# A change to a kernel

A Trainium2 kernel in raw Bass. Each change is traced through the code before it is run; then its result is given, and at the end why.

## The inputs

From the reference program:

~~~python
D_MODEL = 1024
BATCH = 1
SEQ = 256
DEPTH = 1
CTX_LEN = 256
GRID_W = 64
D_MIX = D_MODEL
HEAD_DIM = 64
D_POOL = D_MIX // 4
D_RWKV = (D_MIX - D_POOL) // 2
D_HGRN = D_MIX - D_POOL - D_RWKV
POOL_WINDOWS = (2, 4, 8, 16)
N_POOL_GROUPS = len(POOL_WINDOWS)
POOL_GROUP = D_POOL // N_POOL_GROUPS
H_RWKV = D_RWKV // HEAD_DIM
H_HGRN = D_HGRN // HEAD_DIM
LORA_W = 64
LORA_A = 64
N_DIR = 2
HGRN_CHUNK = 32
D_RWKV_IN = 3 * D_RWKV + N_DIR * (LORA_W + LORA_A)
D_IN = D_POOL + D_RWKV_IN + 2 * D_HGRN + N_DIR * D_HGRN + D_MIX
ALPHA = float((2 * DEPTH) ** 0.25)
BETA = float((8 * DEPTH) ** -0.25)
LN_EPS = 1e-5
GN_EPS = 64e-5
RMS_EPS = 1e-6
DEPTH_2 = 2
SB_HEADS = 8
FOX_HEADS = 8
DSA_HEADS = 8
DSA_KV_HEADS = 2
DSA_GROUP = DSA_HEADS // DSA_KV_HEADS
IDX_HEADS = 4
IDX_DIM = 64
BRANCH_WIDTH = SB_HEADS * HEAD_DIM
N_BRANCH = 3
D_FF = 4 * D_MODEL
ROPE_THETA = 500000.0
ROT_DIM = HEAD_DIM // 4
Q_BLOCK = 128
TOPK_MAX = 256
NORM_EPS = 1e-6
COL_TOTAL = sum(COL_SIZES)
def setup_inputs(seed=0):
    out = dict(first_inputs(seed))
    for name, value in second_inputs(seed + 1).items():
        if name != "x":
            out[name + "_2"] = value
    return out
def setup_inputs(seed=0):
    import zlib
    import numpy as np
    out = dict(_drawn_inputs(seed))
    spreads = {}
    factors = {'rwkv_a0': 4.52,
     'rwkv_gn_g': 3.821,
     'rwkv_gn_b': 5.895,
     'hgrn_norm_g': 3.7,
     'g_final_2': 7.443,
     'pool_scale': 3.165}
    for name, (base, spread) in spreads.items():
        noise = np.random.default_rng([zlib.crc32(name.encode()), seed]).standard_normal(out[name].shape)
        drawn = base * np.exp(spread * noise) if base else spread * noise
        out[name] = jnp.asarray(drawn.astype(out[name].dtype))
    for name, factor in factors.items():
        out[name] = (out[name] * factor).astype(out[name].dtype)
    return out
~~~

## The kernel

This version passes the check below. Parts that the changes do not touch are left out, as marked.

~~~python
import collections
import math
from contextlib import ExitStack
import numpy as np
import concourse.bass as bass
from concourse import mybir
F32 = mybir.dt.float32
I32 = mybir.dt.int32
ALU = mybir.AluOpType
ACT = mybir.ActivationFunctionType
AX = mybir.AxisListType.X
P = 128
D = 1024
KT = D // P
T = 256
HALF = 64
MODC = 3 * D
N_RW = 384
JT = N_RW // P
# ... lines 20 to 26 left out
DECAY = float(np.exp(-0.5))
# ... lines 28 to 107 left out
class Banks:
    def __init__(self, sem, name, plan, loops=0, first=0, banks=NB):
        self.plan, self.loops, self.first, self.banks = plan, loops, first, banks
        self.filled = sem(name + "_filled")
        self.emptied = {"A": sem(name + "_emptied_act"), "D": sem(name + "_emptied_dve")}
# ... lines 113 to 116 left out
    def bank(self, g):
        return self.first + self.at[g] % self.banks
    def _full(self, g):
        return sum(1 for x, _ in self.plan[:self.at[g] + 1] if x)
# ... lines 121 to 125 left out
            sem, n = (self.filled, self.n_filled) if which == "P" else (self.emptied[which], self.n_emptied[which])
            eng.sem_inc(sem, n)
    def wait_filled(self, eng, g, it=0, before=0):
        n = self._full(g) + (0 if before or not self.loops else self.n_filled)
        eng.wait_ge(self.filled, it * self.n_filled + n)
# ... lines 131 to 135 left out
        k, before = self.at[g] - self.banks, 0
# ... lines 137 to 148 left out
class Pool:
    def __init__(self, sem, name, plan, first, banks):
        self.filled = sem(name + "_filled")
        self.emptied = {"A": sem(name + "_emptied_act"), "D": sem(name + "_emptied_dve")}
        self.first, self.at, self.fill, self.empty, self.before = first, {}, {}, {}, {}
# ... lines 154 to 162 left out
    def bank(self, g):
        return self.first + self.at[g]
    def wait_filled(self, eng, g):
        eng.wait_ge(self.filled, self.fill[g])
# ... lines 167 to 179 left out
def order_of_streams():
    turns, steps = list(TAIL), []
    for j in range(JT):
        more = j + 1 < JT
        turns += list("SSS" + "ILHIHILHIHILHIHL")
        if more:
            n = "N" if j else ""
            turns += list(f"IEQ{n}IEQ{n}IEQ{n}IEIEQ{n}EQ{n}IEQ{n}" + "CECHCHECHCHECHCHC" + "Y")
        else:
            turns += list("IQNIQNIQNIQNQNIQNIM" + "CMCMCMCMCMCMCMCM" + "YMNNMNMNNMMMMN")
    met = collections.Counter()
    for x in turns:
        n = len(GROUPS[x])
        steps.append((x, met[x] // n, met[x] % n))
        met[x] += 1
    for x in GROUPS:
        assert met[x] == (1 if x in "TM" else JT) * len(GROUPS[x]), (x, met[x])
    return steps
def run_streams(**streams):
    for x, _, _ in order_of_streams():
        next(streams[x])
    for x in streams.values():
        assert next(x, None) is None
PRODUCTS_FIRST = (1, 6, 7, 5, 2, 3, 4)
PRODUCTS_IN_STEPS = (PRODUCTS_FIRST[0:2], PRODUCTS_FIRST[2:4], PRODUCTS_FIRST[4:6], PRODUCTS_FIRST[6:7])
# ... lines 205 to 211 stand in the diff
          [(f"{x}{d}", e, 2) for d in range(2) for x, e in (("up", "D"), ("low", "A"))], [(f"t0{d}", "A", 1) for d in range(2)]],
    "L": [[(f"lk{d}", "D", 2)] for d in range(2)] + [[(f"akb{d}", "D", 2)] for d in range(2)],
    "I": [x for l in range(1, 7) for x in ([(f"i{l}{d}", "A", 1) for d in range(2)],
                                           [(f"{y}{l}{d}", "D", 1) for d in range(2) for y in ("xt" if l < 6 else "x")])],
    "C": [x for c in range(4) for x in ([(f"rhs{c}{d}", "A", 1) for d in range(2)],
                                        [(f"{y}{c}{d}", "A" if y == "u" else "D", 1) for y in ("us" if c < 3 else "u") for d in range(2)])],
    "Y": [[("y", "D", 1)]],
    "Q": [[], [], [("osq", "A", 1)], [], [], []],
    "N": [[("yc", "D", 1)], [], [("yvar", "A", 1)], [], [], []],
    "M": [[]] * 16,
    "H": [[("itok", "A", 2)], [("diag", "D", 2)], [("lev0", "D", 2)], [("ktok", "A", 1), ("lev1", "D", 2)], [("lev2", "D", 2)],
          [("state", "D", 1), ("lev3", "D", 2)], [("lev4", "D", 2)], [("lev5", "D", 2)], [("lev6", "D", 2)], [("cross", "A", 2)], [], [("o", "D", 1)]],
}
def pool_of(x, j, k):
    if x in "YN" and j == JT - 1:
        return "rwkv"
    if x == "S":
# ... lines 229 to 235 stand in the diff
              + [("colsA", "D"), ("colsB", "D"), ("modT", "D")] + [(f"u{t}", "D") for t in range(4)]
              + [(f"u_{m}", "D") for m in PRODUCTS_FIRST] + [(f"u{t}", "D") for t in range(8, 11)])
PLAN_TOKENS = [(f"xt{k}", "AD"[k % 2], 1) for k in range(KT)]
PLAN_READ = [("lnsum", "D"), ("lnvar", "A")]
# ... lines 240 to 248 left out
def plan_layer():
    p = [("ss1", "A", 1), ("qc0", "A", 1), ("qc1", "A", 1), ("kc", "A", 1), ("qi", "A", 1), ("vc", "A", 1), ("ki", "A", 1), ("wi", "D", 1),
         ("fl", "A", 1)]
    p += [("rqc0", "D", 1), ("rqc1", "D", 1), ("rkc", "D", 1), ("rqi", "D", 1), ("rki", "D", 1)]
    for x in HEAD_PARTS:
        if x == "va":
            p += [(f"dot{n}", "A", 2) for n in range(2)]
        p += [(f"{x}_{m}", "A" if m == 1 else "D", 1) for m in HEAD_PRODUCTS]
    for i in range(len(PAIRS) + 1):
        if i < len(PAIRS):
            p += [(f"z{i}", "A" if PAIRS[i][0] == "A" else "D", 2)]
            p += [(f"gl{i // 2}_{m}", "A" if m == 1 else "D", 1) for m in GATE_STEPS[i % 2][0]]
        if i:
            p += [(f"wT{i - 1}", "A", 2)]
# ... lines 263 to 272 left out
    def wait_filled(self, eng, g, l):
        Pool.wait_filled(self, eng, (g, l))
# ... lines 275 to 278 left out
    def bank(self, g, l):
        return Pool.bank(self, (g, l))
# ... lines 281 to 285 left out
def build(nc, a, out, first=True, second=True, dump=None):
    ctx = ExitStack()
    with ctx:
        sems = {}
        def sem(name):
            if name not in sems:
                sems[name] = ctx.enter_context(nc.semaphore(name))
            return sems[name]
        arena = ctx.enter_context(nc.sbuf_tensor("arena", [P, 207 * 256], F32))
# ... lines 295 to 315 left out
        def eps(x):
            return epsc[:, EPS.index(x):EPS.index(x) + 1]
        def cst(name):
            o, n, of_layers = CONST[name]
            return (const2 if of_layers else const)[:, o:o + n]
# ... lines 321 to 324 left out
        us = take(11 * 512, (11, 512))
# ... lines 326 to 330 left out
        rc = take(JT * 5, (JT, 5))
# ... lines 332 to 342 left out
        dmid, nmid, ecol = take(8, (2, 4)), take(8, (2, 4)), take(16, (2, 2, 4))
# ... lines 344 to 347 left out
        hz = take(6 * 512, (6, 512))
        safe = top[0]
        pl = take(2 * T, (2, T))
        kn, rn = take(512), take(512)
        bt = take(2 * T, (2, T))
        px = take(2 * 512, (2, 512))
# ... lines 354 to 378 left out
        sw, la, cl, km = [slots[1][:, n * 1024:(n + 1) * 1024].rearrange("p (d t) -> p d t", d=2) for n in range(4)]
        nd, n6, xh, xth = [slots[0][:, n * 1024:(n + 1) * 1024].rearrange("p (d u t) -> p d u t", d=2, t=HALF) for n in range(4)]
        xf, lkm = [slots[2][:, n * 2048:(n + 1) * 2048].rearrange("p (d u t) -> p d u t", d=2, t=P) for n in range(2)]
# ... lines 382 to 471 left out
        tl = Pool(sem, "tail", plan_of("tail"), 0, 4)
        rw = Pool(sem, "rwkv", plan_of("rwkv"), 0, 4)
        ep = Pool(sem, "prepare", plan_of("prepare"), 4, 2)
# ... lines 475 to 485 left out
        def bank(b, g, l=None):
            return psum[:, b.bank(g) if l is None else b.bank(g, l), :]
# ... lines 488 to 495 left out
        HALVES = [slice(0, HALF), slice(HALF, P)]
# ... lines 497 to 509 left out
            return w[:, 0:half, 0:T], w[:, 0:half, T:512], w[:, half:KT, 0:T], w[:, half:KT, T:512]
        def token_halves(x, n=P):
            return x[:, 0:half, 0:n], x[:, 0:half, n:2 * n], x[:, half:KT, 0:n], x[:, half:KT, n:2 * n]
        def head_quarters(x, dst):
# ... lines 514 to 519 stand in the diff
        block = ctx.enter_context(nc.Block())
        @block.sync
        def _(sp):
            sp.dma_start(const[:, 0:FIRST_CONST], a["const"][:, 0:FIRST_CONST]).then_inc(s_const, 16)
            for n, (w, c0, c1, s) in enumerate(FIRST):
                if USERS_BEFORE[n]:
                    sp.wait_ge(s_used, USERS_BEFORE[n])
                if n == 2:
                    for i, name in enumerate(("ctx", "x")):
                        sp.dma_start(x4[:, 2 * i:2 * i + 2, :], a[name][0].rearrange("(m p) d -> p m d", p=P)).then_inc(sem("x_landed"), 16)
                if n == 6:
                    sp.dma_start(const[:, FIRST_CONST:], a["const"][:, FIRST_CONST:]).then_inc(s_tables, 16)
                if n == 15:
                    ep.wait_filled(sp, f"btok1_{JT - 1}")
                    rw.wait_filled(sp, f"akb1_{JT - 1}")
                if n == 16:
                    rw.wait_emptied(sp, f"x61_{JT - 1}")
                k0 = 0
                if n == 0:
                    k0 = KT // 2
                    sp.dma_start(ring[:, s, 0:k0, 0:c1 - c0], rows_of(a[w][0], 0, k0, c0, c1)).then_inc(sem("first_half_landed"), 16)
                sp.dma_start(ring[:, s, k0:KT, 0:c1 - c0], rows_of(a[w][0], k0, KT, c0, c1)).then_inc(s_slot[s], 16)
            def chunk(l, i, pieces):
                n = len(FIRST) + i
                if l == 0 and i < SLOTS:
                    sp.wait_ge(s_used, USERS_BEFORE[n])
                    if i == 0:
                        rw.wait_emptied(sp, f"u31_{JT - 1}")
                        rw.wait_filled(sp, f"y_{JT - 1}")
                else:
                    before, end = divmod(l * LAYER_CHUNKS + i - SLOTS, LAYER_CHUNKS)
                    if CHUNK_ENDS[end]:
                        ly.wait_filled(sp, CHUNK_ENDS[end], before)
                    else:
                        sp.wait_ge(sem("down_read"), 6 * before + (end - 28 - (end > 31)) + 1)
                for dst, src in pieces:
                    sp.dma_start(dst, src).then_inc(s_slot[n % SLOTS], 16)
# ... lines 557 to 560 left out
            if second:
                for l in range(LAYERS):
                    for i, pieces in enumerate(LAYER_IN):
# ... lines 564 to 580 left out
                ly.wait_filled(sp, "up1", LAYERS - 1)
                sp.dma_start(gfb, a["g_final_2"].unsqueeze(0).to_broadcast([P, D])).then_inc(sem("final_gain_landed"), 16)
            if dump:
                sp.wait_ge(sem("finished"), 1)
                views = dict(vars_of())
                for name in dump:
                    sp.dma_start(a[name], views[name]).then_inc(s_out, 16)
                sp.wait_ge(s_out, 16 * len(dump))
            else:
                for m in range(2):
                    for n in range(2):
                        en.wait_emptied(sp, f"fin{m}{n}")
                        sp.dma_start(out[0, m * P:(m + 1) * P, n * 512:(n + 1) * 512], fin[:, m, n * 512:(n + 1) * 512]).then_inc(s_out, 16)
                sp.wait_ge(s_out, 64)
        @block.gpsimd
        def _(gp):
# ... lines 597 to 608 left out
            gp.drain()
# ... lines 610 to 613 left out
            if first:
# ... lines 615 to 618 left out
                gp.drain()
                gp.tensor_tensor(t2, x22, t1, ALU.subtract)
                gp.tensor_tensor(t3, x22, x12, ALU.subtract)
                gp.drain()
                gp.tensor_tensor(t4, t2, x21, ALU.subtract)
                gp.drain().then_inc(sem("first_tokens_summed"), 1)
                for i, n in enumerate(FIRST_BY_SEVEN):
# ... lines 626 to 629 left out
                    gp.drain()
                    gp.tensor_tensor(s2, s1, w11, ALU.subtract)
                    gp.tensor_tensor(w21, w11, w21, ALU.subtract)
                    gp.drain().then_inc(sem("first_weights_summed"), 1)
                    gp.tensor_tensor(s4, w12, s2, ALU.subtract)
                    gp.drain().then_inc(sem("first_weights_summed"), 1)
                gp.wait_ge(s_used, 15)
                for x in (lkm, akb, xf, acc):
                    gp.memset(x, 0.0)
                gp.drain().then_inc(sem("zeroed"), 1)
# ... lines 640 to 645 stand in the diff
                        ly.wait_emptied(gp, "br23", l - 1)
                    for i in range(len(HEAD_PARTS)):
                        n = len(FIRST) + 3 + i
# ... lines 649 to 654 left out
                        gp.drain()
                        gp.tensor_tensor(s2, s1, w11, ALU.subtract)
                        gp.tensor_tensor(w21, w11, w21, ALU.subtract)
                        gp.drain().then_inc(sem("head_weights_summed"), 1)
                        gp.tensor_tensor(s4, w12, s2, ALU.subtract)
                        gp.drain().then_inc(sem("head_weights_summed"), 1)
                    for c in range(GATES):
# ... lines 662 to 671 left out
                        gp.drain()
# ... lines 673 to 675 left out
                        gp.drain().then_inc(sem("gate_weights_summed"), 1)
# ... lines 677 to 682 left out
                        gp.drain().then_inc(sem("gate_weights_summed"), 1)
        def norm_sum(pe, take_bank, b, g, ready, l):
            v = take_bank(b, g, l)
            for k in range(KT):
                pe.wait_ge(sem(ready), l * KT + k + 1)
                mm = pe.matmul(v[:, 0:T], cst("ones"), sq[:, k, :], start=k == 0, stop=k == KT - 1)
# ... lines 689 to 698 left out
        def prepare_tensor(pe, j, take_bank, turn):
            for x, w, src in (("w", wup, us[:, 9, :]), ("a", aup, us[:, 10, :])):
                if x == "w" and j == 0:
                    pe.wait_ge(sem("tanh_ready"), 1)
                bs = [take_bank(ep, f"{x}{d}_{j}") for d in range(2)]
                for d, r in enumerate(HALVES):
# ... lines 705 to 712 stand in the diff
            pe.wait_ge(sem("e_bonus"), j + 1)
            b = take_bank(ep, f"bonus_{j}")
            for d in range(2):
                mm = pe.matmul(b[:, 0:T], cst("blocks"), bt[:, d, :], start=d == 0, stop=d == 1)
            mm.then_inc(ep.filled, 1)
            yield
            yield
        def score_tensor(pe, j, take_bank, turn):
            b = take_bank(ep, f"vtok_{j}")
            for c in range(4):
                mm = turn(b[:, c * P:(c + 1) * P], us[:, j + 6, c * P:(c + 1) * P])
            mm.then_inc(ep.filled, 1)
            for d in range(2):
                pe.wait_ge(sem("e_keys"), 2 * j + d + 1)
                for g, src in (("ktok", km), ("btok", la)):
                    b = take_bank(ep, f"{g}{d}_{j}")
                    for c in range(4):
                        mm = turn(b[:, c * P:(c + 1) * P], src[:, d, c * P:(c + 1) * P])
                    mm.then_inc(ep.filled, 1)
            yield
            if j == 0:
                tl.wait_all(pe)
            for d in range(2):
# ... lines 736 to 738 left out
                for c in range(4):
                    for h, m in ((0, 0), (1, 1), (0, 1), (1, 0)):
                        r, q = HALVES[h], slice(c * P + m * HALF, c * P + (m + 1) * HALF)
                        mm = pe.matmul(b[HALVES[m], h, c * HALF:(c + 1) * HALF], la[r, d, q], px[r, d, q], start=True, stop=True)
# ... lines 743 to 790 left out
        def inverse_tensor(pe, j, take_bank, turn):
            for l in range(1, 7):
# ... lines 793 to 803 left out
                for d in range(2):
# ... lines 805 to 811 left out
                    else:
                        corner_units(pe, b, xth[:, d], HALVES[d], wh[:, d], HALVES[d])
                yield
        def chain_tensor(pe, j, take_bank, turn):
            ident = cst("ident")
            for c in range(4):
                for d in range(2):
                    n = seq_chunk(c, d)
                    if c == 0 and d == 0:
                        ep.wait_emptied(pe, f"vtok_{j}")
                        rw.wait_emptied(pe, f"lk1_{j}")
                    b = take_bank(rw, f"rhs{c}{d}_{j}")
                    for h, r in enumerate(HALVES):
                        mm = pe.matmul(b[:, r], lkm[:, d, 4 * h + n, :], vt[:, n, r], start=h == 0, stop=c == 0 and h == 1,
                                       skip_group_check=True)
                    if c:
                        rw.wait_emptied(pe, f"s{c - 1}{d}_{j}")
                        mm = pe.matmul(b[:, 0:P], px[:, d, n * P:(n + 1) * P], rs[:, d, (c - 1) % 2, :], start=False, stop=True,
                                       skip_group_check=True)
                    mm.then_inc(rw.filled, 1)
                yield
                for d in range(2):
# ... lines 834 to 839 stand in the diff
                        mm = pe.matmul(u[:, r], xf[:, d, 4 * h + n, :], rh[:, d, r], start=True, stop=True)
                    mm.then_inc(rw.filled, 1)
                if c < 3:
                    for d in range(2):
                        n = seq_chunk(c, d)
                        if c == 0:
                            ep.wait_emptied(pe, f"btok{d}_{j}")
# ... lines 847 to 853 left out
        def read_tensor(pe, j, take_bank, turn):
# ... lines 855 to 857 left out
            for d in range(2):
                rw.wait_emptied(pe, f"u3{d}_{j}")
                for c in (2, 3):
# ... lines 861 to 865 left out
                    for m, right in ((q, vt[:, n, :]), (2 + q, ru[:, d, c % 2, :])):
                        for h, r in enumerate(HALVES):
# ... lines 868 to 871 left out
        def rwkv_out_tensor(pe, j, take_bank, turn):
            of, pool = y_pool(j), norm_pool(j)
            of.wait_emptied(pe, f"y_{j}")
            pe.matmul(take_bank(pool, f"yc_{j}")[:, 0:T], cst("centre"), yacc[:, j, :], start=True, stop=True).then_inc(pool.filled, 1)
# ... lines 876 to 879 left out
            pe.matmul(b[:, 0:T], cst("blocks"), yacc[:, j, :], start=True, stop=True).then_inc(pool.filled, 1)
# ... lines 881 to 884 left out
        def hgrn_out_tensor(pe, j, take_bank, turn):
# ... lines 886 to 889 left out
            pe.matmul(b[:, 0:T], cst("blocks"), us[:, j, 0:T], start=True, stop=True).then_inc(hg.filled, 1)
# ... lines 891 to 894 left out
        def mixed_out_tensor(pe):
            for n in range(4):
                if n % 2 == 0:
                    w = use_chunk(pe, 15 + n // 2)
                if n == 0:
                    for b in (ep, hg):
                        b.wait_all(pe)
                    pe.wait_ge(sem("o_mixed"), JT)
                    pe.wait_ge(sem("y_mixed"), JT - 1)
# ... lines 904 to 1001 left out
        def layer_tensor(pe, l, take_bank, turn):
# ... lines 1003 to 1051 left out
            for g, of, src in (("rqc0", "qc0", qc[:, 0:2]), ("rqc1", "qc1", qc[:, 2:4]), ("rkc", "kc", kc), ("rqi", "qi", qi)):
                ly.wait_emptied(pe, of, l)
                b = take_bank(ly, g, l)
                pe.matmul(b, cst("rot"), src.rearrange("p a t -> p (a t)"), start=True, stop=True).then_inc(ly.filled, 1)
            ly.wait_emptied(pe, "ki", l)
            b = take_bank(ly, "rki", l)
            pe.matmul(b[:, 0:T], cst("rot"), ki, start=True, stop=True).then_inc(ly.filled, 1)
# ... lines 1059 to 1079 left out
            for i in range(last + 1):
                if i < last:
# ... lines 1082 to 1086 left out
                    kk = kc[:, p // 2] if kind == "C" else {"A": ka, "B": kb}[kind][:, p]
# ... lines 1088 to 1189 left out
        def _(pe):
            ident, ones, blocks = cst("ident"), cst("ones"), cst("blocks")
            def used():
                pe.drain().then_inc(s_used, 1)
            def take_bank(b, g, it=None):
                if it is None:
                    b.wait_free(pe, g)
                else:
                    b.wait_free(pe, g, it)
                return bank(b, g, it)
# ... lines 1200 to 1218 left out
            if first:
# ... lines 1220 to 1285 left out
                def tail_tensor():
                    def gate(n, w):
                        b = take_bank(tl, f"g{n}_0")
# ... lines 1289 to 1292 left out
                        mm.then_inc(tl.filled, 1)
                    w = use_chunk(pe, 7)
                    for t in range(4):
                        project(take_bank(tl, f"fh{t}_0"), t, 7, w, t * P).then_inc(tl.filled, 1)
# ... lines 1297 to 1299 left out
                    for c in (1, 2):
                        for ms in PRODUCTS_IN_STEPS:
                            for m in ms:
                                product(take_bank(tl, f"f{c}_{m}_0"), c, m).then_inc(tl.filled, 1)
# ... lines 1304 to 1306 left out
                    def gain(i):
                        w = use_chunk(pe, 11 + i)
                        b = take_bank(tl, f"gt{i}_0")
                        for k in range(KT):
# ... lines 1311 to 1316 stand in the diff
                        for k in range(KT):
                            mm = pe.matmul(b[:, 0:T], xt[:, k, T + m * P:T + (m + 1) * P], w[:, k, 0:T], start=k == 0, stop=k == KT - 1)
                        mm.then_inc(tl.filled, 1)
# ... lines 1320 to 1324 left out
                    tl.wait_emptied(pe, "pv1_0")
                    for n in range(2):
                        b = take_bank(tl, f"pool{n}_0")
                        for gg in range(2):
                            g = 2 * n + gg
                            for m in range(2):
                                mm = pe.matmul(b[gg * HALF:(gg + 1) * HALF, m * P:(m + 1) * P], pv[:, m, g * HALF:(g + 1) * HALF],
                                               cst(f"pool{g}"), start=True, stop=True)
                        mm.then_inc(tl.filled, 1)
# ... lines 1334 to 1342 left out
                    for n in range(2):
                        b = take_bank(tl, f"pmix{n}_0")
                        tl.wait_emptied(pe, f"pool{n}_0")
# ... lines 1346 to 1348 left out
                        mm.then_inc(tl.filled, 1)
                    b = take_bank(tl, "gtT_0")
                    tl.wait_emptied(pe, "gt1_0")
                    for t in range(KT):
                        mm = turn(b[:, 2 * t:2 * t + 2], grow[0:2, t * P:(t + 1) * P])
                    mm.then_inc(tl.filled, 1)
# ... lines 1355 to 1361 left out
                run_streams(T=tail_tensor(), E=turns_of(prepare_tensor, pe, take_bank, turn), S=turns_of(score_tensor, pe, take_bank, turn),
                            L=turns_of(full_tensor, pe, take_bank, turn), I=turns_of(inverse_tensor, pe, take_bank, turn),
                            C=turns_of(chain_tensor, pe, take_bank, turn), Y=turns_of(read_tensor, pe, take_bank, turn),
                            H=turns_of(hgrn_tensor, pe, take_bank, turn), Q=turns_of(hgrn_out_tensor, pe, take_bank, turn),
                            N=turns_of(rwkv_out_tensor, pe, take_bank, turn), M=mixed_out_tensor(pe))
                pe.wait_ge(sem("y_mixed"), JT)
# ... lines 1368 to 1407 left out
        def norm_scalar(act, b, g, squares, l, done, emptied, wait):
            act.activation(rsq[:, 0:1], one_, ACT.Sqrt)
            for k in range(KT):
                wait(k)
                act.activation(sq[:, k, :], xr[:, k, :], ACT.Square).then_inc(sem(squares), 1)
            b.wait_filled(act, g, l)
            emptied(b, act.activation(rsq, bank(b, g, l)[:, 0:T], ACT.Sqrt, bias=eps(NORM_EPS), scale=1.0 / D))
        def layer_scalar(act, l, copy, done, emptied):
# ... lines 1416 to 1431 left out
            act.drain()
            act.activation(fe[f8], fs[f8], ACT.Abs)
            act.drain()
            act.activation(fe[f8], fe[f8], ACT.Exp, scale=-1.0)
            act.drain()
# ... lines 1437 to 1501 left out
            for c in range(FIRST_SEVEN, 8):
                first_product(f"up{c}")
                for n in (2 * c, 2 * c + 1):
# ... lines 1505 to 1507 left out
                    act.drain()
                    act.activation(v, v, ACT.Square).then_inc(sem("hidden_squared"), 1)
            first_product("dn0")
            act.wait_ge(sem("mlp_added"), 4 * l + 2)
            first_product("dn1")
        def prepare_scalar(act, j, copy, done, emptied):
# ... lines 1514 to 1521 stand in the diff
                    emptied(ep, act.activation(dst[:, d, :], bank(ep, f"{x}{d}_{j}"), ACT.Sigmoid, bias=col(name, 3 * d + j)))
            gates("w", sw, "rwkv_w0")
            yield
            gates("a", la, "rwkv_a0")
            done("e_gates")
# ... lines 1527 to 1530 left out
            for d in range(2):
                if j == 0:
                    act.wait_ge(sem("fh_added"), d + 1)
                for s in (slice(0, T), slice(T, 2 * T)):
                    act.activation(turned(hf[:, d, s], d), hz[:, 3 * d + j, s], ACT.Sigmoid)
                    act.activation(turned(hk[:, d, s], d), hz[:, 3 * d + j, s], ACT.Sigmoid, scale=-1.0)
                if d:
# ... lines 1538 to 1564 stand in the diff
            def tokens(g, dst):
                ep.wait_filled(act, f"{g}_{j}")
                emptied(ep, copy(dst.rearrange("p c t -> p (c t)"), bank(ep, f"{g}_{j}")))
            tokens("vtok", vt)
# ... lines 1569 to 1572 left out
            for d in range(2):
                g = f"low{d}_{j}"
                rw.wait_filled(act, g)
                r = HALVES[1 - d]
# ... lines 1577 to 1583 left out
        def full_scalar(act, j, copy, done, emptied):
            for _ in GROUPS["L"]:
# ... lines 1586 to 1588 left out
        def rwkv_out_scalar(act, j, copy, done, emptied):
# ... lines 1590 to 1592 left out
            act.activation(yacc[:, j, :], bank(pool, f"yc_{j}")[:, 0:T], ACT.Square)
# ... lines 1594 to 1600 left out
            act.drain()
            yield
            act.activation(yacc[:, j, :], yacc[:, j, :], ACT.Exp, scale=-0.5)
# ... lines 1604 to 1606 left out
        def hgrn_out_scalar(act, j, copy, done, emptied):
            hg.wait_emptied(act, f"o_{j}")
            act.activation(us[:, j, 0:T], oacc[:, j, :], ACT.Square)
# ... lines 1610 to 1614 left out
            emptied(hg, act.activation(us[:, j, 0:T], bank(hg, f"osq_{j}")[:, 0:T], ACT.Ln, bias=eps(RMS_EPS), scale=1.0 / HALF))
            act.drain()
            yield
            act.activation(us[:, j, 0:T], us[:, j, 0:T], ACT.Exp, scale=-0.5)
# ... lines 1619 to 1624 left out
        def inverse_scalar(act, j, copy, done, emptied):
            for l in range(1, 7):
                for d in range(2):
                    g = f"i{l}{d}_{j}"
                    r = slice(0, P) if l < 6 else HALVES[d]
# ... lines 1630 to 1635 stand in the diff
                for d in range(2):
                    rw.wait_filled(act, f"rhs{c}{d}_{j}")
                    emptied(rw, copy(rh[:, d, :], bank(rw, f"rhs{c}{d}_{j}")[:, 0:P]))
                yield
# ... lines 1640 to 1643 left out
        def hgrn_scalar(act, j, copy, done, emptied):
# ... lines 1645 to 1656 left out
            for r in HALVES:
# ... lines 1658 to 1666 left out
        def _(act):
            def copy(dst, src, scale=1.0):
                return act.activation(dst, src, ACT.Copy, scale=scale)
            def done(name):
                act.drain().then_inc(sem(name), 1)
            def emptied(b, ins):
                ins.then_inc(b.emptied["A"], 1)
# ... lines 1674 to 1681 left out
            if first:
# ... lines 1683 to 1693 left out
                for k in range(0, KT, 2):
                    xp.wait_filled(act, f"xt{k}")
                    b = bank(xp, f"xt{k}")
                    for s in range(2):
                        ins = act.activation(xt[:, k, s * T:(s + 1) * T], b[:, s * T:(s + 1) * T], ACT.Identity,
                                             bias=modc[:, k, 1 - s:2 - s], scale=modc[:, KT + k, 1 - s:2 - s])
# ... lines 1700 to 1703 left out
                def tail_scalar():
                    def gate(n):
                        tl.wait_filled(act, f"g{n}_0")
                        emptied(tl, act.activation(mix[:, 2 * n:2 * n + 2, :], bank(tl, f"g{n}_0").rearrange("p (a t) -> p a t", a=2), ACT.Silu))
                    for t in range(4):
                        tl.wait_filled(act, f"fh{t}_0")
# ... lines 1710 to 1715 left out
                        act.drain()
# ... lines 1717 to 1723 left out
                    def gain(i):
                        tl.wait_filled(act, f"gt{i}_0")
# ... lines 1726 to 1729 left out
                    for n in range(2):
                        tl.wait_filled(act, f"pool{n}_0")
# ... lines 1732 to 1752 left out
                for k in range(KT):
                    act.wait_ge(sem("centred"), k + 1)
                    act.activation(sq[:, k, :], xr[:, k, :], ACT.Square).then_inc(sem("ln_squared"), 1)
                rd.wait_filled(act, "lnvar")
                emptied(rd, act.activation(rstd_ln, bank(rd, "lnvar")[:, 0:T], ACT.Ln, bias=eps(LN_EPS), scale=1.0 / D))
                act.drain()
# ... lines 1759 to 1806 left out
        def first_vector(dve, done, emptied, bc, fence):
# ... lines 1808 to 1868 left out
            def tail_vector():
# ... lines 1870 to 1892 left out
                for m in range(2):
                    tl.wait_filled(dve, f"pv{m}_0")
# ... lines 1895 to 1897 left out
                for n in range(2):
                    tl.wait_filled(dve, f"pmix{n}_0")
# ... lines 1900 to 1902 left out
                tl.wait_filled(dve, "gtT_0")
# ... lines 1904 to 1928 left out
            dve.sem_inc(rd.emptied["D"], 1)
            dve.wait_ge(sem("ln_scaled"), 1)
            gain = cols[:, COL["g_mix_2"]:COL["g_mix_2"] + KT]
            for k in range(KT):
                dve.scalar_tensor_tensor(xr[:, k, :], xr[:, k, :], col("ln_g", k), rstd_ln, ALU.mult, ALU.mult)
                fence()
# ... lines 1935 to 1950 stand in the diff
                dve.tensor_tensor(km[:, d, :], km[:, d, :], k, ALU.mult)
                fence()
                dve.tensor_tensor(w, c, w, ALU.subtract)
                last = c[:, (0 if d else P - 1)::P]
                e, m = ecol[:, j % 2, d], dmid[:, d]
                dve.scalar_tensor_tensor(e, last, -DECAY, m, ALU.mult, ALU.add)
                fence()
                if d == 0:
                    dve.tensor_tensor(e[:, 0:3], e[:, 0:3], m[:, 1:4], ALU.subtract)
                else:
# ... lines 1961 to 1986 stand in the diff
                dve.tensor_tensor(px[:, d, :], kn, sw[:, d, :], ALU.mult)
                dve.tensor_tensor(rl[:, d, :], us[:, j, T:2 * T], pl[:, d, :], ALU.mult)
                done("s_queries")
            yield
            for d in range(2):
                dve.tensor_copy(xh[:, d], bc(cst("half_ident"), 8))
            fence()
            for d in range(2):
# ... lines 1995 to 1997 left out
                dst = halves_of(xh[:, d].rearrange("p u t -> p (u t)"), 0, not d).rearrange("p (h n) b -> p h n b", h=2)
                src = two(rw, g, 0, T).rearrange("p h (n x) -> p h n x", x=2)[:, :, :, 0 if d else 1]
                emptied(rw, dve.copy_predicated(dst.rearrange("p h n b -> p h (n b)").rearrange("p h (u n) -> p h u n", u=4),
# ... lines 2001 to 2005 left out
        def full_vector(dve, j, done, emptied, bc, fence):
            if j == 0:
                dve.wait_ge(sem("zeroed"), 1)
            for g, dst, masks in (("lk", lkm, ("before", "after")), ("akb", akb.rearrange("p d h m t -> p d (h m) t"), ("upto", "from"))):
                for d in range(2):
                    rw.wait_filled(dve, f"{g}{d}_{j}")
                    emptied(rw, dve.copy_predicated(dst[:, d], bc(cst_int(masks[d]), 8),
                                                    blocks_of(two(rw, f"{g}{d}_{j}").rearrange("p h n -> p (h n)"))))
                    yield
        def inverse_vector(dve, j, done, emptied, bc, fence):
            def put(dst, g, l, up):
                n = 1 << l
                part = lambda v: v.rearrange("p u (n h b) -> p u n h b", h=2, b=n)[:, :, :, int(up), :]
                mask = bc(cst_int(f"half_up{l}" if up else f"half_down{l}"), 8)
                emptied(rw, dve.copy_predicated(part(dst), part(mask), part(blocks_of(bank(rw, g), HALF))))
# ... lines 2021 to 2029 stand in the diff
                        rw.wait_filled(dve, f"t{l}{d}_{j}")
                        put(xth[:, d], f"t{l}{d}_{j}", l, d == 1)
                    else:
# ... lines 2033 to 2038 stand in the diff
                yield
                if c < 3:
                    for d in range(2):
                        n = seq_chunk(c, d)
                        rw.wait_filled(dve, f"s{c}{d}_{j}")
                        emptied(rw, dve.scalar_tensor_tensor(rs[:, d, c % 2, :], bank(rw, f"s{c}{d}_{j}")[:, 0:P],
                                                             ecol[:, j % 2, d, n:n + 1], cst("blocks"), ALU.mult, ALU.mult))
# ... lines 2046 to 2070 left out
        def hgrn_out_vector(dve, j, done, emptied, bc, fence):
            m = mix[:, 5 + j, :]
            if j == 0:
                tl.wait_all(dve)
# ... lines 2075 to 2132 left out
                    emptied(hg, dve.tensor_tensor(hstate, blocks_of(bank(hg, f"state_{j}")[:, 0:T]), bc(cst("blocks"), 2), ALU.mult))
# ... lines 2134 to 2158 left out
        def layer_vector(dve, l, done, emptied, bc, fence):
# ... lines 2160 to 2247 left out
            def masked(i):
# ... lines 2249 to 2252 left out
                bias = cst("causal") if kind == "B" else bias_c
# ... lines 2254 to 2449 left out
        def _(dve):
            def done(name):
                dve.drain().then_inc(sem(name), 1)
            def emptied(b, ins):
                ins.then_inc(b.emptied["D"], 1)
# ... lines 2455 to 2459 left out
            fence = dve.drain
# ... lines 2461 to 2530 left out
~~~

## The check

Each version is built for the chip and then run in the instruction-level simulator with its race detector on. The run must end, and the outputs must be finite and agree with the reference within bounds. A version can fail by a data race, a semaphore race, a deadlock, NaN or inf, wrong values, a read of memory that it has not written, or a refusal by the build. The simulator fills memory that was never written with NaN and refuses most reads of bytes that still belong to an earlier tile.

## Change 1, to the kernel above

~~~diff
--- before.py
+++ after.py
@@ -205,7 +205,7 @@
 GROUPS = {
     "T": [[(f"fh{t}", "A", 1)] for t in range(4)]
          + [[(f"f{c}_{m}", "D", 1) for m in ms] for c in (1, 2) for ms in PRODUCTS_IN_STEPS]
-         + [[("pv0", "D", 1), ("pv1", "D", 1)], [("gt0", "A", 1)], [("pool0", "A", 1), ("pool1", "A", 1)], [("gt1", "A", 1)],
+         + [[("kk1", "A", 1), ("kk2", "A", 1), ("pv0", "D", 1), ("pv1", "D", 1)], [("gt0", "A", 1)], [("pool0", "A", 1), ("pool1", "A", 1)], [("gt1", "A", 1)],
             [("g0", "A", 1)], [("g1", "A", 1)], [("pmix0", "D", 1), ("pmix1", "D", 1), ("gtT", "D", 1)], [("g2", "A", 1)], [("g3", "A", 1)]],
     "E": [[("w0", "A", 1), ("w1", "A", 1)], [("a0", "A", 1), ("a1", "A", 1), ("kk", "A", 1)], [], [], [], [], [], [], [("bonus", "D", 1)], []],
     "S": [[("vtok", "A", 1)] + [(f"{x}{d}", "A", 1) for d in range(2) for x in ("ktok", "btok")],
@@ -229,7 +229,8 @@
         return "rwkv" if k else "prepare"
     return {"T": "tail", "E": "prepare", "Y": "prepare", "N": "hgrn", "Q": "hgrn", "H": "hgrn", "M": "out"}.get(x, "rwkv")
 def plan_of(pool):
-    return [(f"{g}_{j}", e, n) for x, j, k in order_of_streams() for g, e, n in GROUPS[x][k] if pool_of(x, j, k) == pool]
+    return [(f"{g}_{j}", e, n) for x, j, k in order_of_streams() for g, e, n in GROUPS[x][k]
+            if pool_of(x, j, k) == pool and not (g == "kk" and j)]
 def padded(plan, banks=NB):
     return plan + [(None, None)] * (-len(plan) % banks)
 PLAN_SETUP = ([("colsC", "D"), ("mod0", "A"), ("mod1", "A")] + [(f"xr{g}", "D") for g in range(4)] + [("mod2", "A"), ("mod3", "A")]
@@ -514,6 +515,8 @@
             if x[0] == "v":
                 return dst[:, 0, 0:T], dst[:, 1, 0:T], dst[:, 0, T:512], dst[:, 1, T:512]
             return dst[:, 0:2, 0:P], dst[:, 0:2, P:T], dst[:, 2:4, 0:P], dst[:, 2:4, P:T]
+        def norm_of(j):
+            return (rn, hz[:, 0, :], hz[:, 3, :])[j]
         def vars_of():
             return dict(xr=xr, ht=ht)
         N_SMALL = len(STACK_A) + len(STACK_B) + 6
@@ -640,6 +643,7 @@
             if second:
                 if first:
                     gp.wait_ge(sem("h_gates"), JT)
+                    gp.wait_ge(sem("e_keys"), 2 * JT)
                 gp.dma_start(const2, a["const2"]).then_inc(sem("const2_landed"), 16)
                 for l in range(LAYERS):
                     if l:
@@ -705,8 +709,9 @@
                     pe.matmul(bs[d], w[r, j * P:(j + 1) * P], src[r, :], start=True, stop=True).then_inc(ep.filled, 1)
                 if x == "w":
                     yield
-            pe.wait_ge(sem("e_squared"), j + 1)
-            pe.matmul(take_bank(ep, f"kk_{j}"), cst("blocks"), rn, start=True, stop=True).then_inc(ep.filled, 1)
+            if j == 0:
+                pe.wait_ge(sem("e_squared"), 1)
+                pe.matmul(take_bank(ep, "kk_0"), cst("blocks"), rn, start=True, stop=True).then_inc(ep.filled, 1)
             yield
             for _ in range(6):
                 yield
@@ -834,6 +839,7 @@
                     n = seq_chunk(c, d)
                     if c == 0:
                         rw.wait_emptied(pe, f"x6{d}_{j}")
+                        pe.wait_ge(sem("corners_placed"), j + 1)
                     u = take_bank(rw, f"u{c}{d}_{j}")
                     rw.wait_emptied(pe, f"rhs{c}{d}_{j}")
                     for h, r in enumerate(HALVES):
@@ -1311,6 +1317,8 @@
                             mm = pe.matmul(b[0:2, :], silu_c[:, k, :], w[:, k, :], start=k == 0, stop=k == KT - 1)
                         mm.then_inc(tl.filled, 1)
                         used()
+                    for i in (1, 2):
+                        pe.matmul(take_bank(tl, f"kk{i}_0"), cst("blocks"), px[:, i - 1, :], start=True, stop=True).then_inc(tl.filled, 1)
                     w = use_chunk(pe, 10)
                     for m in range(2):
                         b = take_bank(tl, f"pv{m}_0")
@@ -1514,8 +1522,10 @@
             if j:
                 rw.wait_filled(act, f"akb1_{j - 1}")
                 ep.wait_filled(act, f"btok1_{j - 1}")
-            act.activation(rn, us[:, 3 + j, :], ACT.Square, scale=rc[:, j, 0:1])
-            done("e_squared")
+            if j == 0:
+                for i, dst in enumerate((rn, px[:, 0, :], px[:, 1, :])):
+                    act.activation(dst, us[:, 3 + i, :], ACT.Square, scale=rc[:, i, 0:1])
+                done("e_squared")
             def gates(x, dst, name):
                 for d in range(2):
                     ep.wait_filled(act, f"{x}{d}_{j}")
@@ -1538,27 +1548,38 @@
                     copy(iback.rearrange("p (s t) -> p s t", t=T), hi[:, j, :].rearrange("p (s t) -> p s t", t=T)[:, :, ::-1])
                     done("h_gates")
                 yield
-            ep.wait_filled(act, f"kk_{j}")
-            emptied(ep, act.activation(rn, bank(ep, f"kk_{j}"), ACT.Ln, bias=eps(1e-12)))
-            act.drain()
-            yield
-            act.activation(rn, rn, ACT.Exp, scale=-0.5)
-            done("e_norm")
-            yield
-            for d in range(2):
+            def growing(d):
                 act.wait_ge(sem("e_cumulated"), 2 * j + d + 1)
                 for c in range(4):
                     q = slice(c * P, (c + 1) * P)
                     act.activation(sw[:, d, q], sw[:, d, q], ACT.Exp, scale=-DECAY, bias=dmid[:, d, c:c + 1])
-                    if c >= 2:
-                        act.activation(pl[:, d, (c - 2) * P:(c - 1) * P], cl[:, d, q], ACT.Exp, scale=-DECAY, bias=dmid[:, d, c:c + 1])
+            def falling(d):
+                for c in (2, 3):
+                    act.activation(pl[:, d, (c - 2) * P:(c - 1) * P], cl[:, d, c * P:(c + 1) * P], ACT.Exp, scale=-DECAY, bias=dmid[:, d, c:c + 1])
                 act.activation(ecol[:, j % 2, d], ecol[:, j % 2, d], ACT.Exp)
                 act.drain()
                 for c in range(4):
                     q = slice(c * P, (c + 1) * P)
                     act.activation(cl[:, d, q], cl[:, d, q], ACT.Exp, scale=DECAY, bias=nmid[:, d, c:c + 1])
                 done("e_decays")
-                yield
+            if j == 0:
+                ep.wait_filled(act, "kk_0")
+                emptied(ep, act.activation(rn, bank(ep, "kk_0"), ACT.Ln, bias=eps(1e-12)))
+                for i in (1, 2):
+                    tl.wait_filled(act, f"kk{i}_0")
+                    emptied(tl, act.activation(norm_of(i), bank(tl, f"kk{i}_0"), ACT.Ln, bias=eps(1e-12)))
+                act.drain()
+                for i in range(JT):
+                    act.activation(norm_of(i), norm_of(i), ACT.Exp, scale=-0.5)
+                done("e_norm")
+            growing(0)
+            falling(0)
+            yield
+            yield
+            yield
+            growing(1)
+            yield
+            falling(1)
             yield
             yield
         def score_scalar(act, j, copy, done, emptied):
@@ -1630,6 +1651,12 @@
                     rw.wait_filled(act, g)
                     emptied(rw, copy(wh[r, d].rearrange("p u t -> p (u t)"), bank(rw, g)[r]))
                 yield
+                if l == 6:
+                    act.wait_ge(sem("corners_ready"), j + 1)
+                    for d in range(2):
+                        for r in HALVES:
+                            copy(xf[r, d, :, r], xh[r, d])
+                    done("corners_placed")
                 yield
         def chain_scalar(act, j, copy, done, emptied):
             for c in range(4):
@@ -1935,16 +1962,14 @@
                 dve.tensor_scalar(raw[:, k, :], xr[:, k, :], col("ln_b", k), gain[:, k:k + 1], ALU.add, ALU.mult).then_inc(sem("raw1_ready"), 1)
                 dve.tensor_scalar(xr[:, k, :], xr[:, k, :], col("ln_b", k), None, ALU.add).then_inc(sem("residual_ready"), 1)
         def prepare_vector(dve, j, done, emptied, bc, fence):
-            yield
-            yield
             k = us[:, 3 + j, :]
-            for d in range(2):
-                if d == 0:
-                    dve.wait_ge(sem("e_gates"), j + 1)
+            def cumulated(d):
                 w, c = sw[:, d, :], cl[:, d, :]
                 dve.tensor_tensor_scan(turned(c, d), cst("keep"), turned(w, d), 0.0, ALU.mult, ALU.add)
                 dve.tensor_scalar(km[:, d, :], la[:, d, :], rc[:, j, 1:2], rc[:, j, 2:3], ALU.mult, ALU.add)
                 fence()
+            def levelled(d):
+                w, c = sw[:, d, :], cl[:, d, :]
                 at = HALF - 1 + d
                 dve.tensor_scalar(dmid[:, d], c[:, at::P], DECAY, None, ALU.mult)
                 dve.tensor_scalar(nmid[:, d], c[:, at::P], -DECAY, None, ALU.mult)
@@ -1961,26 +1986,38 @@
                     dve.tensor_tensor(e[:, 1::2], e[:, 1::2], m[:, 0::2], ALU.subtract)
                     dve.tensor_tensor(e[:, 0:1], e[:, 0:1], m[:, 3:4], ALU.subtract)
                 done("e_cumulated")
-                yield
-            yield
-            dve.wait_ge(sem("e_norm"), j + 1)
-            dve.scalar_tensor_tensor(kn, k, rc[:, j, 0:1], rn, ALU.mult, ALU.mult)
-            for d in range(2):
-                dve.scalar_tensor_tensor(bt[:, d, :], us[:, j, T:2 * T], rc[:, j, 3 + d:4 + d], km[:, d, T:2 * T], ALU.mult, ALU.mult)
-            fence()
-            done("e_bonus")
-            yield
-            for d in range(2):
+            def keyed(d):
                 dve.tensor_tensor(la[:, d, :], kn, la[:, d, :], ALU.mult)
                 dve.wait_ge(sem("e_decays"), 2 * j + d + 1)
                 dve.tensor_tensor(km[:, d, :], km[:, d, :], cl[:, d, :], ALU.mult)
                 fence()
                 dve.scalar_tensor_tensor(la[:, d, :], la[:, d, :], -1.0, cl[:, d, :], ALU.mult, ALU.mult)
                 done("e_keys")
-                yield
+            yield
+            yield
+            dve.wait_ge(sem("e_gates"), j + 1)
+            cumulated(0)
+            levelled(0)
+            yield
+            cumulated(1)
+            yield
+            yield
+            yield
+            levelled(1)
+            for d in range(2):
+                dve.scalar_tensor_tensor(bt[:, d, :], us[:, j, T:2 * T], rc[:, j, 3 + d:4 + d], km[:, d, T:2 * T], ALU.mult, ALU.mult)
+            done("e_bonus")
+            yield
+            if j == 0:
+                dve.wait_ge(sem("e_norm"), 1)
+            dve.scalar_tensor_tensor(kn, k, rc[:, j, 0:1], norm_of(j), ALU.mult, ALU.mult)
+            fence()
+            yield
+            keyed(0)
             yield
             ep.wait_filled(dve, f"bonus_{j}")
             emptied(ep, dve.tensor_tensor(bon[:, j, :], bank(ep, f"bonus_{j}")[:, 0:T], us[:, 6 + j, T:2 * T], ALU.mult))
+            keyed(1)
             yield
         def score_vector(dve, j, done, emptied, bc, fence):
             for d in range(2):
@@ -2021,9 +2058,6 @@
             for l in range(1, 7):
                 yield
                 for d in range(2):
-                    if l == 6:
-                        for r in HALVES:
-                            dve.tensor_copy(xf[r, d, :, r], xh[r, d])
                     rw.wait_filled(dve, f"x{l}{d}_{j}")
                     if l < 6:
                         put(xh[:, d], f"x{l}{d}_{j}", l, d == 0)
@@ -2033,6 +2067,8 @@
                         r, q = HALVES[d], HALVES[1 - d]
                         emptied(rw, dve.tensor_copy(xf[r, d, :, q], blocks_of(bank(rw, f"x6{d}_{j}")[r], HALF)))
                 fence()
+                if l == 5:
+                    done("corners_ready")
                 yield
         def chain_vector(dve, j, done, emptied, bc, fence):
             for c in range(4):
~~~

### Trace

1. Hunks in order.
   - `GROUPS["T"]`: `kk1`, `kk2` (A, one bank each) join the tail group of `pv0`, `pv1`.
   - `plan_of`: drops `kk_1`, `kk_2` from pool "prepare".
   - `norm_of`: `rn`, `hz[:,0]`, `hz[:,3]`.
   - gpsimd: one more wait, `e_keys >= 2*JT`, before the `const2` DMA.
   - `prepare_tensor`: `kk_0` only.
   - `chain_tensor`: new wait on `corners_placed`.
   - `tail_tensor`: two matmuls reading `px[:,0]`, `px[:,1]`.
   - `prepare_scalar`: three squares at j=0; norms at j=0; decays split into `growing` and `falling`.
   - `inverse_scalar`: ACT copies `xh` into `xf`, `corners_placed`.
   - `prepare_vector`: reordered into `cumulated`, `levelled`, `keyed`.
   - `inverse_vector`: the `xh` to `xf` copies removed; `corners_ready` at l=5.

2. Do the generators still make ten yields per j, as the ten "E" groups ask? Vector: two empty segments (0, 1), `cumulated(0)` with `levelled(0)` (2), `cumulated(1)` (3), two empty (4, 5), `levelled(1)` with the bonus (6), `kn` (7), `keyed(0)` (8), `bon` with `keyed(1)` (9): ten. ACT formerly had w, a part with omitted lines, d0, d1, Ln, Exp, two decays and two empties. The old tail after the d loop made six yields; the new tail makes three, one after `growing(1)`, one after `falling(1)` and one last: six. The counts agree.

3. Waits inside "E". ACT segment 4 needs `e_cumulated` 2j+1, from vector segment 2. ACT 7 needs 2j+2, from vector 6. Vector 7 needs `e_norm` 1, from ACT 4. Vector 8 needs `e_decays` 2j+1, from ACT 4; vector 9 needs 2j+2, from ACT 8. PE's bonus in its segment 8 needs `e_bonus` from vector 6. Every producer sits in an earlier segment, so no cycle arises here. For j=2: `e_cumulated` 5 and 6, `e_decays` 5 and 6, consistent.

4. Is `km` still the unscaled value when `bt` reads both directions? The `bt` instructions stand in segment 6, after `levelled(1)` ends in `done("e_cumulated")`, a drain, and before `keyed(0)` in segment 8. `cumulated(1)` ends with a fence before `levelled(1)`. The Trainium skill's Vector page says same-engine read-after-write needs a guard; these drains supply it.

5. Does `hz[:,0]` or `hz[:,3]` still hold data that is needed? At j=0 ACT reads `hz[:, 3*d]` for d=0 and 1, having waited for `fh_added`, then writes the norms there after `done("h_gates")`. Trips j=1 and j=2 read rows 1, 4 and 2, 5. The last norm read, `norm_of(2)`, is in vector segment 7 before `keyed`, whose drained `e_keys` reaches 6 at the end; gpsimd now waits for 6 before overwriting with `const2`. That reuse is ordered.

6. The `kk1`, `kk2` matmuls read `px`, written by ACT under `e_squared`. PE waits on `e_squared` in "E" segment 1, ahead of the tail step if TAIL puts it first. TAIL is left out, so that order, the order in which ACT empties "tail" banks, and any aliases of `px` cannot be settled. `rc[:, i, 0:1]` and `us[:, 4:6]` are likewise produced in omitted lines. Operands are plain SBUF fp32 and the destinations are 512-column banks, which fit one 2 KiB bank each.

7. Corners, producer side. Vector's last write of `xh` is `put(xh[:, d], ...)` at l=5, followed by `fence()` and `corners_ready`, value j+1. ACT waits for j+1 at l=6, copies four blocks `xf[r, d, :, r]` from `xh[r, d]`, shape [64, 8, 64], and drains into `corners_placed`. PE waits for j+1 before the c=0 `u` matmuls, the first readers of `xf`. Vector's `x6` copies write `xf[r, d, :, q]` with r and q opposite halves, so they are disjoint from ACT's. The zeroing by gpsimd reaches ACT through vector's wait on `zeroed`. The data flow is right.

8. Next use of `xh` for j=0 and j=1. Vector refills `xh` with the identity in `score_vector` of j+1. It has by then waited for `s0d_j`, filled by PE after a `u` that waited on `corners_placed`. ACT's read is therefore before the overwrite.

9. Last use, j=2. `xh` lives in `slots[0]`: `nd, n6, xh, xth = slots[0][:, n*1024:...]`, four times 1024 floats, the size of one ring slot (8 x 512). Does a weight load reuse it? The sync engine has:
   - `if n == 15:` waits for `btok1_2` and `akb1_2` filled, which ends the reads of `la` and `km` in slot 1;
   - `if n == 16: rw.wait_emptied(sp, f"x61_{JT - 1}")`, then `sp.dma_start(ring[:, s, ...])`.

   Waiting for the last inverse step before chunk 16 makes sense only for slot 0, whose `xth` and `xh` are read until then. The `slots` definition and `FIRST` are omitted, but these waits and sizes point to that mapping.

10. What did that wait cover? Before the change, vector issued its `xh` to `xf` copies for each d before the `x6` copy carrying the emptied increment, and vector's queue is strict FIFO, so `x61_2` emptied stood behind the `xh` reads. After it, the reads are on ACT.

11. Does anything place ACT's four copies before `x61_2` emptied? PE fills `x61_2` after ACT's `i6` copies are emptied, but in `inverse_scalar` the corner copies come after those, past a `yield`. Vector at l=6 waits only for `x6d_2` filled, then copies and increments; it never waits for `corners_placed`. The only waiter on `corners_placed` is PE in the chain, later. `USERS_BEFORE[16]` counts PE's `used()` for earlier chunks; its value is left out, yet a release of the slot's earlier weights precedes its use as `xh`. The diff adds no wait in the sync block.

12. So ACT may still be reading `xh[r, 1]` of j=2 while chunk 16's DMA writes slot 0. The Trainium skill's architecture overview says engines are parallel processors joined only by semaphores; nothing joins these two accesses. ACT's four copies of 512 elements start about when PE runs the l=6 corners, so the overlap is also plausible in time, and unordered on any schedule.

13. Forecast: the reordered preparation and the norms in `hz` hold; the hidden TAIL order leaves a smaller doubt about bank waits. The strongest fault is the moved `xh` read, which loses the protection that `x61_2` emptied gave against the chunk 16 load. A data race between ACT's read and the DMA write is expected.

Verdict before the run: it fails with a data race (chance of passing: 10 in 100).

### Result

The version failed with a data race.

~~~text
RaceCondition: Single-core race (core 0)
WRITE(arena) without proper synchronization with prior op READ(arena) which is Activation instruction #286, but this WRITE is only synchronized with Activation instructions through #285. The current op is SDMA packets on HWDGE queue of SP (qSPDynamicHW) engines 0,1,2,3,4,5,6,7,8,9,10,11,12,13,14,15 (#21 on engine 0).
Prior Instruction I-9911 : ACT Activation wait:S[corners_ready]>=3 out=[dt.float32@arena_set+8192:[[52992, 64], [128, 8], [1, 64]]] in=[dt.float32@arena_set+2048:[[52992, 64], [1, 512]], 0, 1, 0] func=ActivationFunctionType.Copy 
Current Instruction I-90 :  SP DMACopy wait:S[rwkv_emptied_dve]>=96 out=[dt.float32@arena_set:[[52992, 128], [512, 8], [1, 512]]] in=[dt.float32@in_w_out_set+512:[[1024, 128], [131072, 8], [1, 512]]] queue=qSPDynamicHW mode=Copy oob_is_err=True cce_op=AluOpType.bypass single_packet=False ant_dge_precooked=True  update:S[slot0_landed]+=16
~~~

## Trying a fix

Steps 9 to 12 found it. I-9911, waiting on `corners_ready` >= 3, is ACT's first j=2 corner copy, reading `xh` at +2048. I-90, slot 0's load, waits only for `rwkv_emptied_dve` >= 96. It must also wait for the drained `corners_placed` at `JT`.

~~~diff
--- before.py
+++ after.py
@@ -538,4 +538,5 @@
                 if n == 16:
                     rw.wait_emptied(sp, f"x61_{JT - 1}")
+                    sp.wait_ge(sem("corners_placed"), JT)
                 k0 = 0
                 if n == 0:
~~~

`corners_placed` rises by one per j, on a drain after all four copies, so a count of 3 places every ACT read of `xh` before the load. The old wait still guards `xth`. No cycle appears: the last "I" step stands before the "M" steps that use chunk 16. The remaining doubt is a second fault hidden behind this one, likely around the left-out `TAIL` or buffer aliases. Chance of passing: 85 in 100.

The patched version passed the check.

The passing run confirms the missing wait; it was not run on a chip. The patch cures the fault, adding no more order than slot 0's load needs; it gives up the load's start beside ACT's last copies. The cause's "It must also wait" is too strong: vector could instead wait for `corners_placed` before the `x61` copy of j=2, holding vector there. `FIRST` is left out, but the message bears out that slot 0's load is chunk 16: it waits on `rwkv_emptied_dve`, the semaphore behind the `x61` wait at `n == 16`, and the passing patch adds its wait there.

## Why change 1 failed

The rule that decides the case is in the Trainium skill's architecture overview: engines run in parallel, and unsynchronised access to one memory is a hazard. Before change 1, vector issued the corner copies ahead of the copy that frees the slot, so its in-order queue put the load behind them. A chip could give wrong values too, since weights may replace `xh` before ACT reads it; not run.

The trace in hindsight. Steps 9 to 12 decided it. The slot mapping, which step 9 inferred from waits and sizes because its lines are left out, agrees with the addresses in the message. The `xh[r, 1]` that step 12 singles out is among the exposed reads; the message names a copy from `xh[r, 0]`. Step 11's order of the `i6` copies before `x61_2` rested on left-out lines; the message's coverage of ACT up to the instruction before the corner copy agrees with it.

The doubt of step 6 about the TAIL order and the "tail" banks is settled for the simulator, as the patched version differs from the failing one only in one wait. How `const2` overlaps `hz`, which step 5 takes up, stays unprinted.

To carry over. When a read of a reused buffer moves to another engine, check every wait that frees the buffer: one satisfied by the old engine's later increment covers the read only if something orders the read before that increment, and a correct wait in the new engine's consumers need not do so.
